# A change to a kernel

A Trainium2 kernel in raw Bass. Each change is traced through the code before it is run; then its result is given, and at the end why.

## The inputs

From the reference program:

~~~python
D_MODEL = 2048
BATCH = 1
SEQ = 512
DEPTH = 1
DEC_BATCH = 8
DEC_SEQ = 16
PAST_LEN = 512
CHUNK = 64
CONV_DIM = 1024
CONV_WIDTH = 31
DN_HEADS = 8
DN_DK = 128
DN_DV = 128
DN_KEY = DN_HEADS * DN_DK
DN_VAL = DN_HEADS * DN_DV
DN_CONV_WIDTH = 4
DN_CONV_CH = 2 * DN_KEY + DN_VAL
N_BRANCH = 2
PEER_HEADS = 8
PEER_QDIM = 256
PEER_HALF = PEER_QDIM // 2
N_KEYS = 128
N_EXPERTS = N_KEYS * N_KEYS
PEER_TOPK = 16
PEER_BLOCK = 64
EPS = 1e-6
IN_SPLITS = (2 * CONV_DIM, DN_CONV_CH, DN_HEADS, DN_HEADS, DN_VAL, N_BRANCH * D_MODEL)
IN_DIM = sum(IN_SPLITS)
kernel_name = 'streaming_conv_gdn_peer'
_drawn_inputs = setup_inputs
def setup_inputs(seed: int = 0) -> dict:
    key = jax.random.key(seed)
    ks = jax.random.split(key, 32)
    f32 = jnp.float32
    def nrm(k, shape, s):
        return jax.random.normal(k, shape, f32) * s
    L = DEPTH
    dt = jnp.exp(jax.random.uniform(ks[13], (L, DN_HEADS), f32, np.log(1e-3), np.log(1e-1)))
    return {
        'x_prompt': nrm(ks[0], (BATCH, SEQ, D_MODEL), 1.0),
        'x_sample': nrm(ks[1], (DEC_BATCH, DEC_SEQ, D_MODEL), 1.0),
        'state_conformer_conv': nrm(ks[2], (L, DEC_BATCH, CONV_WIDTH - 1, CONV_DIM), 0.5),
        'state_delta_conv': nrm(ks[3], (L, DEC_BATCH, DN_CONV_WIDTH - 1, DN_CONV_CH), 1.0),
        'state_delta': nrm(ks[4], (L, DEC_BATCH, DN_HEADS, DN_DK, DN_DV), 0.1),
        'norm_mix_g': 1.0 + nrm(ks[5], (L, D_MODEL), 0.02),
        'w_in': nrm(ks[6], (L, D_MODEL, IN_DIM), D_MODEL ** -0.5),
        'conv_dw_w': nrm(ks[7], (L, CONV_WIDTH, CONV_DIM), CONV_WIDTH ** -0.5),
        'conv_dw_b': nrm(ks[8], (L, CONV_DIM), 0.02),
        'conv_ln_g': 1.0 + nrm(ks[9], (L, CONV_DIM), 0.02),
        'conv_ln_b': nrm(ks[10], (L, CONV_DIM), 0.02),
        'conv_pw2': nrm(ks[11], (L, CONV_DIM, D_MODEL), CONV_DIM ** -0.5),
        'dn_conv_w': nrm(ks[12], (L, DN_CONV_WIDTH, DN_CONV_CH), DN_CONV_WIDTH ** -0.5),
        'dn_a_log': jnp.log(jax.random.uniform(ks[14], (L, DN_HEADS), f32, 1.0, 16.0)),
        'dn_dt_bias': dt + jnp.log(-jnp.expm1(-dt)),
        'dn_norm_g': 1.0 + nrm(ks[15], (L, DN_DV), 0.02),
        'dn_w_o': nrm(ks[16], (L, DN_VAL, D_MODEL), DN_VAL ** -0.5),
        'w_out': nrm(ks[17], (L, D_MODEL, D_MODEL), D_MODEL ** -0.5),
        'norm_ffn_g': 1.0 + nrm(ks[18], (L, D_MODEL), 0.02),
        'peer_w_q': nrm(ks[19], (L, D_MODEL, PEER_HEADS * PEER_QDIM), D_MODEL ** -0.5),
        'peer_sub_keys': nrm(ks[20], (L, PEER_HEADS, 2, N_KEYS, PEER_HALF), PEER_HALF ** -0.5),
        'peer_u': nrm(ks[21], (L, N_EXPERTS, D_MODEL), D_MODEL ** -0.5),
        'peer_v': nrm(ks[22], (L, N_EXPERTS, D_MODEL), 0.5),
        'norm_final_g': 1.0 + nrm(ks[23], (D_MODEL,), 0.02),
    }
def setup_inputs(seed=0):
    import zlib
    import numpy as np
    out = dict(_drawn_inputs(seed))
    spreads = {}
    factors = {'conv_ln_b': 8.201,
     'dn_norm_g': 9.749,
     'norm_final_g': 23.699,
     'conv_dw_b': 2.795,
     'conv_ln_g': 3.432,
     'norm_ffn_g': 2.727}
    for name, (base, spread) in spreads.items():
        noise = np.random.default_rng([zlib.crc32(name.encode()), seed]).standard_normal(out[name].shape)
        drawn = base * np.exp(spread * noise) if base else spread * noise
        out[name] = __import__('jax').numpy.asarray(drawn.astype(out[name].dtype))
    for name, factor in factors.items():
        out[name] = (out[name] * factor).astype(out[name].dtype)
    return out
~~~

## The kernel

This version passes the check below. Parts that the changes do not touch are left out, as marked.

~~~python
from contextlib import ExitStack
import concourse.bass as bass
from concourse import mybir
P = 128
D = 2048
NP_TOK = 512
NB, NT = 8, 16
T = NP_TOK + NB * NT
TILES = T // P
PT = NP_TOK // P
KD = D // P
CONV = 1024
CW = 31
NC = CONV // P
H = 8
DCW = 4
PH = 8
TOPK = 16
NK = 128
NE = NK * NK
HP = 2 * PH
SLOTS = PH * TOPK
EPS = 1e-6
LEVELS = 7
OCW = 256
NOC = D // OCW
F32 = mybir.dt.float32
F32R = mybir.dt.float32r
U32 = mybir.dt.uint32
ALU = mybir.AluOpType
ACT = mybir.ActivationFunctionType
X = mybir.AxisListType.X
PCOLS = {}
_o = 0
for _n, _w in (("mix_g", KD), ("conv_w", NC * CW), ("conv_b", NC), ("ln_g", NC), ("ln_b", NC),
               ("dconv_w", 3 * H * DCW), ("dn_g", 1), ("dt_bias", H), ("a_log", H)):
    PCOLS[_n] = (_o, _w)
    _o += _w
PW = _o
IDENT, ONES, TRI_P, TRI_S, BLK_S, LEV0 = range(6)
NCONST = LEV0 + LEVELS
KINDS = ("q", "k", "v", "gate", "glu")
QPAD = NP_TOK + DCW - 1 + NB * (NT + DCW - 1)
CPAD = NP_TOK + CW - 1 + NB * (NT + CW - 1)
QLEN = QPAD - (DCW - 1)
CLEN = CPAD - (CW - 1)
DT = 3
TD = DT * P
GT = TILES - DT
ET = 4
CHUNKS = NK // ET
SPLIT = 2
WHOLE = ET - SPLIT
UNIT = 8 * P
# ... lines 55 to 57 left out
SELW = (3 * DT + 2 * GT) * SLOTS
UW = 2 * UNIT
# ... lines 60 to 64 left out
def build(nc, x_prompt, x_sample, consts, params, conv_prefix, dconv_prefix, state_in, w_ba, w_first, w_units,
          keys, ffn_g, final_g, peer_u, peer_v, u_units, v_units,
          y_prompt, y_sample, conv_new_p, dconv_new_p, state_new_p, conv_new_s, dconv_new_s, state_new_s):
    with ExitStack() as ctx:
        first = ctx.enter_context(ExitStack())
        def sb(name, shape, dt=F32):
            return first.enter_context(nc.sbuf_tensor(name, shape, dt))
        dram = {n: nc.dram_tensor(n, shape, F32, kind="Internal").ap() for n, shape in (
            ("gates_T", (2 * KD, P, T)), ("qkv_dram", (3, P, H * T)), ("conv_dram", (P, NC * T)),
            ("x1_spill", (P, TILES * D)), ("xg_spill", (P, GT, D)), ("gates_dram", (NK, P, TD)))}
# ... lines 75 to 77 left out
        def sem(name):
            first_sems.append(first.enter_context(nc.semaphore(name)))
            return first_sems[-1]
        with ExitStack() as later:
            later.enter_context(nc.sbuf_tensor("first_const", [P, P], F32))
# ... lines 83 to 87 left out
        CT, QT, VT, KT, XHI, XLO, TM = 0, 5120, 10240, 15360, 20480, 30720, 40960
        HW = 8 * P
        RING = 5
        with ExitStack() as later:
            later.enter_context(nc.sbuf_tensor("first_below_vt", [P, VT], F32))
            hi5, lo5 = (later.enter_context(nc.sbuf_tensor(n, [P, RING, HW], F32R)) for n in ("hi5", "lo5"))
            xhi1, xlo1 = (later.enter_context(nc.sbuf_tensor(n, [P, KD, T], F32R)) for n in ("xhi1", "xlo1"))
        with ExitStack() as later:
            later.enter_context(nc.sbuf_tensor("first_below_kt", [P, KT], F32))
            hi2, lo2 = (later.enter_context(nc.sbuf_tensor(n, [P, 2, HW], F32R)) for n in ("hi2", "lo2"))
        KEEP = 20480
# ... lines 99 to 133 left out
        ld_par, ld_pre, ld_x = sem("ld_par"), sem("ld_pre"), [sem(f"ld_x{t}") for t in range(TILES)]
        pace = {e: sem(f"pace_{e}") for e in ("sp", "act", "pe", "dve", "pool")}
        ready0 = sem("ready0")
        msq, rsq, root, xscaled, xtr, xevac, x_hi, x_lo = (
            sem(n) for n in ("msq", "rsq", "root", "xscaled", "xtr", "xevac", "x_hi", "x_lo"))
        ba_mm, ba_act, ba_dve = sem("ba_mm"), sem("ba_act"), sem("ba_dve")
        a_link, d_link = sem("a_link"), sem("d_link")
        def wreg(eng, name, s, v):
            eng.wait_ge(s, v)
            eng.sem_inc(pace[name], 1)
        class Link:
            def __init__(self, eng, name, s, base=0, loop=False):
                self.eng, self.name, self.s, self.base, self.n, self.loop = eng, name, s, base, 0, loop
            def __call__(self, ins):
                self.n += 1
                ins.then_inc(self.s, 1)
                if self.loop:
                    wreg(self.eng, self.name, self.s, self.base + self.n)
                else:
                    self.eng.wait_ge(self.s, self.base + self.n)
# ... lines 154 to 156 left out
        raw_ld, hi_done, lo_done, unit_done = [sem(f"raw_ld{i}") for i in range(2)], sem("hi_done"), sem("lo_done"), sem("unit_done")
# ... lines 158 to 174 left out
        evac = {kd: sem(f"evac_{kd}") for kd in "qkv"}
        evac["gate"] = sem("evac_gate")
        conv_done = {kd: sem(f"conv_done_{kd}") for kd in "qkv"}
        silu_done = {kd: sem(f"silu_done_{kd}") for kd in "qkv"}
        stage_done = {kd: sem(f"stage_done_{kd}") for kd in "qkv"}
        prefix_done = {kd: sem(f"prefix_done_{kd}") for kd in "qkv"}
        prefix_done["c"], cstate_out = (ctx.enter_context(nc.semaphore(n)) for n in ("prefix_done_c", "cstate_out"))
        sq_done = {kd: sem(f"sq_done_{kd}") for kd in "qk"}
        mm_sum = {kd: sem(f"mm_sum_{kd}") for kd in "qk"}
        norm_root = {kd: sem(f"norm_root_{kd}") for kd in "qk"}
        norm_inv = {kd: sem(f"norm_inv_{kd}") for kd in "qk"}
        norm_done = {kd: sem(f"norm_done_{kd}") for kd in "qk"}
        qkv_st = {kd: sem(f"qkv_st_{kd}") for kd in "qkv"}
        glu_done, cconv_done, cconv_out = sem("glu_done"), sem("cconv_done"), sem("cconv_out")
        dve_loop = sem("dve_loop")
# ... lines 190 to 201 left out
        ln_sum, ln_mean, ln_cent, ln_sq, ln_root, ln_scaled, ln_out = (
            sem(n) for n in ("ln_sum", "ln_mean", "ln_cent", "ln_sq", "ln_root", "ln_scaled", "ln_out"))
        ln_sqmm, c_st = sem("ln_sqmm"), sem("c_st")
# ... lines 205 to 213 left out
        dd = {n: sem(f"dd_{n}") for n in (
# ... lines 215 to 217 left out
        dd_link_d = sem("dd_link_d")
        kqv_ld, st_out = sem("kqv_ld"), sem("st_out")
        s1_ld, s2_ld = [sem(f"s1_ld{i}") for i in range(3)], [sem(f"s2_ld{i}") for i in range(5)]
        gate_mm, gate_act, gate_st = sem("gate_mm"), sem("gate_act"), sem("gate_st")
        gate_out = at(CT + 4096, T)
        out_done, next_ld = sem("out_done"), sem("next_ld")
# ... lines 224 to 229 left out
        def _(sp):
            def load(n, place):
                sp.dma_start(raw_w(place), w_first[bass.ds(n, 1)].rearrange("a p n -> p (a n)")).then_inc(raw_ld[place % 2], 16)
            def store(row, wait, u):
                wait(gate_act, u * 2 + 2)
                sp.dma_start(gates_T[bass.ds(row, 1)].rearrange("a p n -> p (a n)"), gate_out).then_inc(gate_st, 16)
# ... lines 236 to 272 left out
            with sp.Fori(0, PT) as t:
                def wait(s, val):
                    wreg(sp, "sp", s, val)
                for u in range(GTILE):
# ... lines 277 to 279 left out
                    store(t * GTILE + (GLN - H + u), wait, t * GTILE + (GLN + u))
# ... lines 281 to 293 left out
            def late_store(u):
                store(U0 + u - H, wait, U0 + u)
# ... lines 296 to 345 left out
            for r in range(2):
                sp.dma_start(at(MRING + r * D, D), w_units[r]).then_inc(next_ld, 16)
# ... lines 348 to 572 left out
        def _(act):
# ... lines 574 to 603 left out
            for s in ("v", "k"):
                act.sem_inc(silu_done[s], 1)
            for s in qkv_st.values():
                act.sem_inc(s, 16)
# ... lines 608 to 619 left out
            act.sem_inc(ba_act, 1)
            act.sem_inc(norm_root["q"], 1)
# ... lines 622 to 639 left out
            def iteration(c, wait, more):
# ... lines 641 to 651 left out
                else:
                    wait(unit_done, NPROJ - 4)
                    high(NPROJ, NPROJ, lambda s, v: wait(s, min(v, NPROJ - 4) if s is unit_done else v))
# ... lines 655 to 657 left out
                else:
                    wait(unit_done, NPROJ - 3)
                    high(NPROJ + 1, NPROJ + 1, lambda s, v: wait(s, min(v, NPROJ - 3) if s is unit_done else v))
# ... lines 661 to 884 left out
        def _(v):
# ... lines 886 to 893 left out
            def mean_square(t):
                v.wait_ge(ld_x[t], 16)
                v.tensor_tensor_reduce(out=at(CT, D), in0=xin[:, t, :], in1=xin[:, t, :], scale=1.0 / D, scalar=EPS,
                                       op0=ALU.mult, op1=ALU.add, accum_out=small[:, 8 + t:9 + t]).then_inc(msq, 1)
                v.wait_ge(root, t + 1)
                v.reciprocal(small[:, 24 + t:25 + t], small[:, 16 + t:17 + t]).then_inc(rsq, 1)
            def evac_x(n):
# ... lines 901 to 905 left out
                v.tensor_tensor(xraw[t % 2][:, 8 * half:8 * half + 8, :], ps8(n % 3),
                                mixg[:, 8 * half:8 * half + 8].unsqueeze(2).to_broadcast([P, 8, P]), ALU.mult).then_inc(xevac, 1)
            def low_x(n):
# ... lines 909 to 911 left out
                v.tensor_tensor(xlo1[:, k8, cols], xraw[t % 2][:, k8, :], xhi1[:, k8, cols].bitcast(F32), ALU.subtract).then_inc(x_lo, 1)
            def low(n, place, wait):
                wait(hi_done, n + 1)
                v.tensor_tensor(lo_w(place), raw_w(place), hi_w(place).bitcast(F32), ALU.subtract).then_inc(lo_done, 1)
# ... lines 916 to 938 left out
            for s in (*conv_done.values(), glu_done, cconv_done):
                v.sem_inc(s, 1)
            for s in norm_done.values():
                v.sem_inc(s, 1)
            v.sem_inc(norm_root["k"], 1)
# ... lines 944 to 947 left out
            v.sem_inc(ba_dve, 1)
# ... lines 949 to 954 left out
            def iteration(c, wait, more):
                n = [0]
                def mark(ins):
                    n[0] += 1
                    ins.then_inc(dve_loop, 1)
# ... lines 960 to 962 left out
                def tap(i, kd, j, before):
# ... lines 964 to 968 left out
                    ins = v.scalar_tensor_tensor(dst, pad[:, j:j + QLEN], wc, dst, ALU.mult, ALU.add)
                    if j < DCW - 1:
                        return mark(ins)
                    ins.then_inc(conv_done[kd], 1)
# ... lines 973 to 982 left out
                if more:
                    low(c * 10 + 10, 10, wait)
                    low(c * 10 + 11, 11, wait)
# ... lines 986 to 989 left out
                for j in range(DCW):
                    bv = tap(2, "v", j, bv)
                    if j == 0 and more:
                        low(c * 10 + 12, 12, wait)
                if more:
                    low(c * 10 + 13, 13, wait)
# ... lines 996 to 1013 left out
                for j in range(CW):
# ... lines 1015 to 1026 left out
                    if more and j % 5 == 2:
                        low(c * 10 + (14 + j // 5), 14 + j // 5, wait)
# ... lines 1029 to 1034 left out
                v.tensor_tensor(fullc[:, NP_TOK:T].rearrange("p (b w) -> p b w", b=NB), sa, sb1, ALU.add).then_inc(cconv_out, 1)
                v.sem_inc(cconv_done, 1)
# ... lines 1037 to 1041 left out
            v.tensor_tensor(cT, cT, mean, ALU.subtract).then_inc(ln_cent, 1)
# ... lines 1043 to 1049 left out
            def delta(t, streams, w, tot, gsrc, bsrc, lk, cols):
# ... lines 1051 to 1055 left out
                v.sem_inc(dd["init"], 1)
# ... lines 1057 to 1063 left out
                v.sem_inc(dd["gexp_in"], 1)
# ... lines 1065 to 1086 left out
                for l in range(lev):
# ... lines 1088 to 1094 left out
                    for g in range(2):
                        hs = slice(4 * g, 4 * g + 4)
                        if l < lev - 1:
# ... lines 1098 to 1100 left out
                            v.tensor_tensor(tb[:, hs, :], tb[:, hs, :], ps8(2)[:, hs, :], ALU.subtract).then_inc(dd["t"], 1)
# ... lines 1102 to 1106 left out
                        v.tensor_tensor(ttb[:, hs, :], ttb[:, hs, :], ps8(3)[:, hs, :], ALU.subtract).then_inc(dd["tt"], 1)
# ... lines 1108 to 1115 left out
                v.tensor_tensor(vc, vc, tb, ALU.subtract).then_inc(dd["r2"], 1)
# ... lines 1117 to 1124 left out
                v.sem_inc(dd["oss"], 1)
# ... lines 1126 to 1128 left out
                if not streams:
                    w(dd["sup"], tot(1, 1))
                    lk(v.tensor_tensor(st_p, st_p, bc(smalld[:, 64:72]), ALU.mult))
                    v.tensor_tensor(st_p, st_p, ps8(3), ALU.add).then_inc(dd["snew"], 2)
                    w(dd["snew"], tot(2, 2))
                else:
# ... lines 1135 to 1137 left out
                    for h in range(H):
# ... lines 1139 to 1142 left out
                        v.tensor_tensor(dmb, atl[:, h, :].unsqueeze(1).to_broadcast([P, NB, P]),
                                        bmask[:, NT - 1::NT].unsqueeze(2).to_broadcast([P, NB, P]), ALU.mult).then_inc(dd["dm"], 1)
# ... lines 1145 to 1148 left out
                        v.tensor_tensor(st_h, st_h, ps8(3), ALU.add).then_inc(dd["snew"], 2)
# ... lines 1150 to 1157 left out
            v.sem_inc(ready0, 1)
# ... lines 1159 to 1168 left out
        def _(pool):
            def low(n):
                pool.wait_ge(hi_done, n + 1)
                if n < NPROJ + 2:
                    pool.wait_ge(unit_done, n - 2)
                pool.tensor_tensor(lo_w(n), raw_w(n), hi_w(n).bitcast(F32), ALU.subtract).then_inc(lo_done, 1)
            def iteration(c, wait, more):
# ... lines 1176 to 1197 left out
            for s in stage_done.values():
                pool.sem_inc(s, 1)
# ... lines 1200 to 1206 left out
        class Stage:
            def __init__(self, name):
                self.name, self.mem, self.sems = name, ctx.enter_context(ExitStack()), []
                self.pace = {e: self.sem(f"pace_{e}") for e in ("sp", "act", "pe", "dve", "pool")}
                self.run = ctx.enter_context(ExitStack())
            def sb(self, name, shape, dt=F32):
                return self.mem.enter_context(nc.sbuf_tensor(f"{self.name}_{name}", shape, dt))
            def sem(self, name):
                self.sems.append(self.mem.enter_context(nc.semaphore(f"{self.name}_{name}")))
                return self.sems[-1]
            def count(self, eng, name, s, v):
                eng.wait_ge(s, v)
                eng.sem_inc(self.pace[name], 1)
# ... lines 1220 to 1244 left out
        first.close()
# ... lines 1246 to 1250 left out
        sel = ctx.enter_context(nc.sbuf_tensor("sel", [P, SELW], F32))
        st = Stage("d")
        MN, EN, QN = KD, 2 * NOC, HP
        ring = [at(KT + i * D, UW) for i in range(2)]
        nsm = st.sb("nsm", [P, 4, TILES])
        iota_i, iota16 = st.sb("iota_i", [P, TOPK], mybir.dt.int32), st.sb("iota16", [P, TOPK])
        with ExitStack() as early:
            mhi, mlo = (early.enter_context(nc.sbuf_tensor(f"d_{n}", [P, KD, T], F32R)) for n in ("mhi", "mlo"))
            whi, wlo = (early.enter_context(nc.sbuf_tensor(f"d_{n}", [P, 2, UW], F32R)) for n in ("whi", "wlo"))
        cz, of = cT, oT
        mring = [at(MRING + r * UW, UW) for r in range(2)]
        gin = [at(VT + i * 2 * T, 2, T) for i in range(2)]
# ... lines 1263 to 1269 stand in the diff
                n *= d
            for s in spans:
                if s[1] - s[0] >= n:
                    break
            s[0] += n
            w = keep[:, s[0] - n:s[0]]
            if len(dims) == 3:
                return w.rearrange("p (a b c) -> p a b c", a=dims[0], b=dims[1])
            return w if len(dims) == 1 else w.rearrange("p (a b) -> p a b", a=dims[0])
        XC = -(-(VT - KD * TD) // TD)
        keyT = at(VT, HP, NK)
        qh = area(T)
        sc = [area(TILES, P) for _ in range(2)]
        gate, ex = area(TILES, TOPK), area(TILES, TOPK)
        sc2 = area(TILES, P)
        stop_, itop = area(2, TILES, TOPK), area(2, TILES, TOPK)
        itop_u = area(2, TILES, TOPK).bitcast(U32)
        chosen = sel[:, 0:3 * DT * SLOTS].rearrange("p (t a s) -> p a t s", a=3, s=SLOTS)
        gidx = sel[:, 3 * DT * SLOTS:(3 * DT + GT) * SLOTS].rearrange("p (a s) -> p a s", s=SLOTS).bitcast(U32)
        ggate = sel[:, (3 * DT + GT) * SLOTS:].rearrange("p (a s) -> p a s", s=SLOTS)
        NCAND = 5 * TOPK
        NS = TILES * TOPK
        cand, cand2 = area(TILES, NCAND), area(TILES, NCAND)
        stf = area(TILES, TOPK)
# ... lines 1294 to 1300 stand in the diff
        gin_ld = [st.sem(f"gin_ld{i}") for i in range(2)]
        m_mm, mg_t, mg_out, m_hi, m_lo = (st.sem(n) for n in ("m_mm", "mg_t", "mg_out", "m_hi", "m_lo"))
        w_hi, w_lo, w_done, wo_mm, wo_add, xr_ld, g_ld = (
            st.sem(n) for n in ("w_hi", "w_lo", "w_done", "wo_mm", "wo_add", "xr_ld", "g_ld"))
        n_sq, n_root, n_rs, n_done, n_tr, n_hi, n_lo, spill_done, eps_set, xlo_free = (
            st.sem(n) for n in ("n_sq", "n_root", "n_rs", "n_done", "n_tr", "n_hi", "n_lo", "spill_done", "eps_set", "xlo_free"))
# ... lines 1307 to 1312 stand in the diff
        TR_BANK = (3, 0, 3, 0, 3, 0, 1, 2, 3, 2)
        ADDED = NOC * TILES
        def rows_of(x, t, half):
            return x[:, half * 8:half * 8 + 8, t * P:(t + 1) * P]
        @block.sync
        def _(sp, st=st):
            def load(n, r):
                sp.dma_start(ring[r], w_units[bass.ds(n, 1)].rearrange("a p n -> p (a n)")).then_inc(unit_ld[r], 16)
            def merge_load(n, r):
                sp.dma_start(mring[r], w_units[bass.ds(n, 1)].rearrange("a p n -> p (a n)")).then_inc(m_ld[r], 16)
            def gates(n, slot):
                for j in range(2):
                    sp.dma_start(gin[slot][:, j, :], gates_T[bass.ds(n + j * KD, 1)].rearrange("a p n -> p (a n)")).then_inc(gin_ld[slot], 16)
            sp.dma_start(cz.rearrange("p c t -> p (c t)"), conv_dram).then_inc(cz_ld, 16)
            for k in range(2):
                gates(k, k)
                load(MN + k, k)
            with sp.Fori(0, MN // 2 - 1) as i:
                for r in range(2):
                    st.count(sp, "sp", m_mm, 2 * i + r + 1)
                    merge_load(2 * i + (r + 2), r)
                    st.count(sp, "sp", mg_out, 2 * i + r + 1)
                    gates(2 * i + (r + 2), r)
            sp.wait_ge(m_mm, MN)
            sp.dma_start(x1[:, 0:PT, :], x_prompt.rearrange("(t p) d -> p t d", p=P)).then_inc(xr_ld, 16)
            sp.dma_start(x1[:, PT, :], x_sample).then_inc(xr_ld, 16)
            sp.wait_ge(mg_out, MN)
            sp.dma_start(gain, ffn_g).then_inc(g_ld, 16)
            with sp.Fori(0, EN // 2) as i:
                for r in range(2):
                    st.count(sp, "sp", w_lo, 2 * i + r + 1)
                    load(2 * i + (MN + 2 + r), r)
            for t in range(TILES):
                sp.wait_ge(wo_add, TILES * (NOC - 1) + t + 1 + TILES)
                sp.dma_start(x1_spill[:, t * D:(t + 1) * D], x1[:, t, :]).then_inc(x1_out[t], 16)
# ... lines 1348 to 1356 stand in the diff
        @block.tensor
        def _(pe, st=st):
            def branch(r, j):
                w3 = mring[r].rearrange("p (k c) -> p k c", c=P)
                x = of if j else cz
                for k in range(8):
                    for o, c in TCOLS:
                        m = pe.matmul(ps[2 * r + j][:, o:o + c.stop - c.start], w3[:, 8 * j + k, :], x[:, k, c], start=k == 0, stop=k == 7)
                return m
            for r in range(2):
                branch(r, 1)
            pe.wait_ge(cz_ld, 16)
            for r in range(2):
                branch(r, 0).then_inc(m_mm, 1)
            with pe.Fori(1, MN // 2) as i:
                for r in range(2):
                    st.count(pe, "pe", m_ld[r], 16 * i)
                    st.count(pe, "pe", mg_out, 2 * i + r - 1)
                    branch(r, 0)
                    branch(r, 1).then_inc(m_mm, 1)
            def weights(kh):
                return tuple(w[:, kh, :].rearrange("p (k c) -> p k c", k=8) for w in (whi, wlo))
            def high(t, kh, wh):
                for k in range(8):
                    for x in (mhi, mlo):
                        m = pe.matmul(oc_bank(t), x[:, 8 * kh + k, t * P:(t + 1) * P], wh[:, k, :], start=kh == 0 and k == 0 and x is mhi, stop=False)
            def low(t, kh, wl):
                for k in range(8):
                    m = pe.matmul(oc_bank(t), mhi[:, 8 * kh + k, t * P:(t + 1) * P], wl[:, k, :], start=False, stop=kh == 1 and k == 7)
                return m
            pe.sem_inc(w_done, 2)
            pe.wait_ge(m_lo, 8)
            pe.wait_ge(mg_out, MN)
            with pe.Fori(0, NOC - 1) as oc:
                for kh in range(2):
                    wh, wl = weights(kh)
                    st.count(pe, "pe", w_hi, 2 * oc + kh + 1)
                    if kh:
                        pe.wait_ge(m_lo, MN)
                    for t in range(TILES):
                        if kh == 0:
                            st.count(pe, "pe", wo_add, oc * TILES + t + 1)
                        high(t, kh, wh)
                    st.count(pe, "pe", w_lo, 2 * oc + kh + 1)
                    for t in range(TILES):
                        m = low(t, kh, wl)
# ... lines 1403 to 1406 left out
                    else:
                        st.count(pe, "pe", wo_mm, oc * TILES + TILES)
                        pe.sem_inc(w_done, 1)
# ... lines 1410 to 1425 left out
            for t in range(TILES):
                pe.wait_ge(wo_add, (NOC - 1) * TILES + t + 1)
                for kh in range(2):
                    wh, wl = weights(kh)
                    pe.wait_ge(w_hi, EN - 1 + kh)
                    high(t, kh, wh)
                    pe.wait_ge(w_lo, EN - 1 + kh)
                    m = low(t, kh, wl)
# ... lines 1434 to 1438 left out
            def scores(j, r):
                st.count(pe, "pe", q_evac, j + 1)
                st.count(pe, "pe", s_evac, j + 1)
# ... lines 1442 to 1445 left out
            def query_rows(r, cols, k0, k1, lows):
                wh, wl = (w[:, r, :].rearrange("p (k c) -> p k c", c=P) for w in (whi, wlo))
                for k in range(k0, k1):
                    for w, x in ((wl, mhi),) if lows else ((wh, mhi), (wh, mlo)):
                        for o, c in cols:
                            m = pe.matmul(ps[r][:, o:o + c.stop - c.start], w[:, k, :], x[:, k, c],
                                          start=not lows and k == 0 and x is mhi, stop=lows and k == KD - 1)
                return m
            def query(i, r, first):
                j = 2 * i + r
                st.count(pe, "pe", w_hi, j + (EN + 1))
                if not first:
                    st.count(pe, "pe", q_evac, j - 1)
                query_rows(r, TCOLS, 0, 4, False)
                if first:
# ... lines 1461 to 1467 stand in the diff
            query_rows(0, TCOLS[:1], 0, KD, False)
            pe.wait_ge(w_lo, EN + 1)
            query_rows(0, TCOLS[:1], 0, KD, True)
            transpose(4)
            pe.wait_ge(n_lo, 2 * TILES)
            query_rows(0, TCOLS[1:], 0, KD, False)
            query_rows(0, TCOLS[1:], 0, KD, True).then_inc(q_mm, 1)
            query(0, 1, True)
            with pe.Fori(1, QN // 2) as i:
                for r in range(2):
                    query(i, r, False)
            scores(QN - 1, 1)
        @block.scalar
        def _(act, st=st):
            def merged(n):
                st.count(act, "act", mg_out, n + 1)
                act.activation(mhi[:, bass.ds(n, 1), :].rearrange("p a t -> p (a t)"), mrow, ACT.Copy).then_inc(m_hi, 1)
            def weight(m, r):
                st.count(act, "act", unit_ld[r], 8 * m + (16 - 8 * r))
                if type(m) is int:
                    act.wait_ge(m_mm, MN - 1 + r)
                st.count(act, "act", w_done, m + 1)
                act.activation(whi[:, r, :], ring[r], ACT.Copy).then_inc(w_hi, 1)
            with act.Fori(0, MN - 1) as n:
                merged(n)
            weight(0, 0)
            merged(MN - 1)
            weight(1, 1)
            with act.Fori(1, EN // 2) as i:
                for r in range(2):
                    weight(2 * i + r, r)
            def square(t):
# ... lines 1500 to 1502 left out
                act.activation(nsm[:, 2, t:t + 1], nsm[:, 0, t:t + 1], ACT.Sqrt, bias=nsm[:, 1, 0:1], scale=1.0 / D).then_inc(n_root, 1)
# ... lines 1504 to 1507 left out
            def query_weight(j, r):
                st.count(act, "act", unit_ld[r], 8 * j + (8 * EN + 16 - 8 * r))
                if type(j) is int:
                    act.wait_ge(wo_mm, NOC * TILES)
                else:
                    st.count(act, "act", q_mm, j - 1)
                act.activation(whi[:, r, :], ring[r], ACT.Copy).then_inc(w_hi, 1)
# ... lines 1515 to 1527 left out
            act.sem_inc(s_evac, 2)
# ... lines 1529 to 1554 left out
        def _(v, st=st):
            v.memset(nsm[:, 0, :], 0.0).then_inc(eps_set, 1)
            v.memset(nsm[:, 1, :], EPS).then_inc(eps_set, 1)
            with v.Fori(0, MN // 2) as i:
                for r in range(2):
# ... lines 1560 to 1562 left out
                    for j in range(2):
                        g3 = gin[r][:, j, :].rearrange("p (a b) -> p a b", a=2)
                        v.tensor_tensor(g3, g3, halves(ps[2 * r + j][:]), ALU.mult).then_inc(mg_t, 1)
                    st.count(v, "dve", mg_t, 4 * i + 2 * r + 2)
                    v.tensor_tensor(mrow, gin[r][:, 0, :], gin[r][:, 1, :], ALU.add).then_inc(mg_out, 1)
                    st.count(v, "dve", mg_out, n + 1)
                    st.count(v, "dve", m_hi, n + 1)
                    lo, hi = (w[:, bass.ds(n, 1), :].rearrange("p a t -> p (a t)") for w in (mlo, mhi))
                    v.tensor_tensor(lo, mrow, hi.bitcast(F32), ALU.subtract).then_inc(m_lo, 1)
                    st.count(v, "dve", m_lo, n + 1)
            v.sem_inc(wo_add, TILES)
            v.wait_ge(xr_ld, 32)
            def add(oc, t):
                st.count(v, "dve", wo_mm, oc * TILES + t + 1)
                part = x1[:, t, bass.ds(oc * OCW, OCW)]
                v.tensor_tensor(part, part, oc_bank(t), ALU.add).then_inc(wo_add, 1)
            with v.Fori(0, NOC - 1) as oc:
                for t in range(TILES):
                    add(oc, t)
# ... lines 1582 to 1588 left out
            def low_rows(t):
                for half in range(2):
                    v.wait_ge(n_hi, 2 * t + half + 1)
                    v.tensor_tensor(rows_of(mlo, t, half), ps8(TR_BANK[2 * t + half]), rows_of(mhi, t, half).bitcast(F32), ALU.subtract).then_inc(n_lo, 1)
            add(NOC - 1, 0)
            for t in range(1, TILES):
                add(NOC - 1, t)
# ... lines 1596 to 1601 left out
            v.sem_inc(tk_done, 2)
            v.memset(gate, 0.0).then_inc(sel_pre, 1)
            v.wait_ge(spill_done, 16)
            def top_half(h, q, link):
                st.count(v, "dve", s_evac, 2 * h + q + 3)
                for t in range(TILES):
                    ins = v.max(stop_[:, q, t, 0:8], sc[q][:, t, :])
                link(ins)
                for t in range(TILES):
                    v.max_index(itop_u[:, q, t, 0:8], stop_[:, q, t, 0:8], sc[q][:, t, :])
                    ins = v.match_replace(sc2[:, t, :], stop_[:, q, t, 0:8], sc[q][:, t, :], -3.0e38)
                link(ins)
                for t in range(TILES):
                    ins = v.max(stop_[:, q, t, 8:16], sc2[:, t, :])
                link(ins)
                for t in range(TILES):
                    ins = v.max_index(itop_u[:, q, t, 8:16], stop_[:, q, t, 8:16], sc2[:, t, :])
                link(ins)
                v.sem_inc(tk_done, 1)
            def candidates(link):
                v.tensor_copy(itop, itop_u)
                for o, a0, na, nb in ((0, 0, 2, 16), (32, 2, 2, 8), (48, 4, 4, 4), (64, 8, 8, 2)):
                    ins = v.tensor_tensor(cand[:, :, o:o + na * nb].rearrange("p t (a b) -> p t a b", a=na),
                                          stop_[:, 0, :, a0:a0 + na].unsqueeze(3).to_broadcast([P, TILES, na, nb]),
                                          stop_[:, 1, :, 0:nb].unsqueeze(2).to_broadcast([P, TILES, na, nb]), ALU.add)
                link(ins)
                pt = pos.rearrange("p (t k) -> p t k", t=TILES)
                for t in range(TILES):
                    ins = v.max(stf[:, t, 0:8], cand[:, t, :])
                link(ins)
                for t in range(TILES):
                    v.max_index(pt[:, t, 0:8], stf[:, t, 0:8], cand[:, t, :])
                    ins = v.match_replace(cand2[:, t, :], stf[:, t, 0:8], cand[:, t, :], -3.0e38)
                link(ins)
                for t in range(TILES):
                    ins = v.max(stf[:, t, 8:16], cand2[:, t, :])
                link(ins)
# ... lines 1639 to 1645 stand in the diff
                link(v.tensor_tensor(wide, full, group, ALU.logical_shift_left))
                v.tensor_scalar(digit[:, 0, :], wide, 5, None, ALU.logical_shift_right)
                link(v.tensor_scalar(narrow, wide, 31, None, ALU.bitwise_and))
# ... lines 1649 to 1665 stand in the diff
                g3 = got.rearrange("p q (t k) -> p q t k", t=TILES)
                for q in range(2):
                    v.tensor_copy(chosen[:, q, :, slots], g3[:, q, 0:DT, :])
                v.scalar_tensor_tensor(gidx[:, :, slots], g3[:, 0, DT:, :], float(NK), g3[:, 1, DT:, :], ALU.mult, ALU.add)
                link(v.tensor_reduce(red, ex, X, ALU.add))
# ... lines 1671 to 1689 stand in the diff
        def _(pool, st=st):
            pool.iota(iota_i[:], pattern=[[1, TOPK]], base=0, channel_multiplier=0).then_inc(iota_st, 1)
            pool.wait_ge(iota_st, 1)
            pool.tensor_copy(iota16[:], iota_i[:]).then_inc(iota_st, 1)
            with pool.Fori(0, EN // 2) as i:
                for r in range(2):
# ... lines 1696 to 1705 stand in the diff
        def sem2(name):
            return ctx.enter_context(nc.semaphore(name))
        whi, wlo = sb2("whi", [P, 2, UNIT], F32R), sb2("wlo", [P, 2, UNIT], F32R)
        aT = sb2("aT", [P, 2 * WHOLE, TD])
        ahi, vhi = sb2("ahi", [P, 2 * SPLIT, TD], F32R), sb2("vhi", [P, 2, 2 * SPLIT * P], F32R)
        rows2 = keep[:, 2 * KD * TD:2 * KD * TD + 2 * GT * D]
        x1g = rows2[:, 0:GT * D].rearrange("p (t d) -> p t d", t=GT)
        xg = rows2[:, GT * D:2 * GT * D].rearrange("p (t d) -> p t d", t=GT)
        chosen2 = sel[:, 0:3 * DT * SLOTS].rearrange("p (a s) -> p a s", s=SLOTS)
        gidx2 = sel[:, 3 * DT * SLOTS:(3 * DT + GT) * SLOTS].rearrange("p (a s) -> p a s", s=SLOTS).bitcast(U32)
        ggate2 = sel[:, (3 * DT + GT) * SLOTS:].rearrange("p (a s) -> p a s", s=SLOTS)
        gbuf, hbuf = sb2("gbuf", [P, 2, TD]), sb2("hbuf", [P, 2, TD])
        work = sb2("work", [P, KD * TD + 4 * D + 4 * UNIT])
        def wk(off, *dims):
            n = 1
            for d in dims:
                n *= d
            w = work[:, off:off + n]
            if len(dims) == 2:
                w = w.rearrange("p (a b) -> p a b", a=dims[0])
            return w
        ROWS, RAW = KD * TD, KD * TD + 4 * D
        accT = wk(0, KD, TD)
        urow = [wk(ROWS + i * D, D) for i in range(2)]
        vrow = [wk(ROWS + (2 + i) * D, D) for i in range(2)]
        uraw = [wk(RAW + i * UNIT, UNIT) for i in range(2)]
        vraw = [wk(RAW + (2 + i) * UNIT, UNIT) for i in range(2)]
        stage = [wk(0, NK, GTOK), wk(ROWS + D, NK, GTOK)]
# ... lines 1734 to 1737 left out
        fin_dense = keep[:, 0:DT * D].rearrange("p (t d) -> p t d", t=DT)
        fin_gain, fin_junk = keep[:, DT * D:(DT + 1) * D], keep[:, (DT + 1) * D:(DT + 2) * D]
# ... lines 1740 to 1744 left out
        pace2 = {e: sem2(f"pace2_{e}") for e in ("sp", "act", "pe", "dve", "pool")}
        def wait_count(eng, name, s, v):
            eng.wait_ge(s, v)
            eng.sem_inc(pace2[name], 1)
# ... lines 1749 to 1763 left out
        f_eps, f_tr, f_add, f_ld, f_ready, f_sq, f_root, f_rs, f_y, f_out = (
            sem2("f_" + n) for n in ("eps", "tr", "add", "ld", "ready", "sq", "root", "rs", "y", "out"))
# ... lines 1766 to 1795 left out
        def _(sp):
# ... lines 1797 to 1817 left out
            def phase(c, par, ut, vt, has_u):
                if is_first(c):
# ... lines 1820 to 1829 left out
                    sp.dma_start(rows2[:, 0:GT * D], x1_spill[:, DT * D:]).then_inc(x1g_ld, 16)
# ... lines 1831 to 1842 left out
            sp.dma_start(fin_dense.rearrange("p t d -> p (t d)"), x1_spill[:, 0:DT * D]).then_inc(f_ld, 16)
# ... lines 1844 to 1849 left out
        def _(pe):
# ... lines 1851 to 1855 left out
            pe.sem_inc(g_mm, 2)
            pe.sem_inc(unit_free, 2)
            pe.sem_inc(v_mm, 4)
# ... lines 1859 to 1932 left out
        def _(act):
            act.sem_inc(g_evac, 2)
            act.sem_inc(gelu_done, 2)
# ... lines 1936 to 1942 left out
            def high_pre(m):
                act.wait_ge(pre_ld[m % PRE], 16 * (m // PRE) + 16)
                act.wait_ge(unit_free, m + 1)
                act.activation(whi[:, m % 2, :], pre[m % PRE], ACT.Copy).then_inc(hi_done, 1)
# ... lines 1947 to 1976 left out
            def high(n, r, ld):
                wait_count(act, "act", un_ld[r], ld)
                wait_count(act, "act", unit_free, n + 1)
                act.activation(whi[:, r, :], uraw[r], ACT.Copy).then_inc(hi_done, 1)
# ... lines 1981 to 1989 left out
            def high_v(n, r, ld, last=None):
                if last is None:
                    wait_count(act, "act", vn_ld[r], ld)
                else:
                    act.wait_ge(vl_ld[last % 4], 16 * (last // 4) + 16)
# ... lines 1995 to 2003 left out
            def root(i):
# ... lines 2005 to 2007 left out
                act.activation(fin_small[:, 1, i:i + 1], fin_small[:, 0, i:i + 1], ACT.Sqrt, bias=fin_eps[:, 0:1], scale=1.0 / D).then_inc(f_root, 1)
            def phase(c, par, ut, vt, has_u):
                first = is_first(c)
# ... lines 2011 to 2044 left out
        def _(v):
# ... lines 2046 to 2051 left out
            v.sem_inc(a_done, 2)
            v.sem_inc(lo_done, 2)
            v.wait_ge(iota_ready, 2)
            iota_b = iota_k[:].unsqueeze(1).to_broadcast([P, GB, NK])
            def group(q, r):
                tok, late = bass.ds(q * GB, GB), bass.ds(q * GB + GB // 2, GB // 2)
                wait_count(v, "dve", g_mm, q + 1)
                v.tensor_tensor(oneh[r][1], iota_b, selT[:, 0, tok].unsqueeze(2).to_broadcast([P, GB, NK]), ALU.is_equal).then_inc(oh_row, 1)
# ... lines 2060 to 2062 left out
                v.tensor_tensor(part, part, selT[:, 2, late].unsqueeze(2).to_broadcast([P, GB // 2, NK]), ALU.mult).then_inc(oh_key, 1)
            def low_pre(n, slot, r):
                wait_count(v, "dve", hi_done, n + 1)
                v.tensor_tensor(wlo[:, r, :], pre[slot], whi[:, r, :].bitcast(F32), ALU.subtract).then_inc(lo_done, 1)
# ... lines 2067 to 2095 left out
            v.sem_inc(a_done, WHOLE)
            for e in range(SPLIT):
                v.wait_ge(a_hi, e + 1)
                v.tensor_tensor(alo[:, e, :], aT[:, WHOLE + e, :], ahi[:, e, :].bitcast(F32), ALU.subtract).then_inc(a_done, 1)
            v.sem_inc(v_add, 4)
            v.sem_inc(u_used, 2)
            v.sem_inc(v_used, 2)
            v.sem_inc(gcoef, 1)
            v.wait_ge(xg_ld, 16)
            def low(n, r):
                wait_count(v, "dve", hi_done, n + 1)
                v.tensor_tensor(wlo[:, r, :], uraw[r], whi[:, r, :].bitcast(F32), ALU.subtract).then_inc(lo_done, 1)
# ... lines 2108 to 2114 left out
            def low_a(n, r, slot):
                wait_count(v, "dve", a_hi, n + 1)
                v.tensor_tensor(alo[:, slot, :], hbuf[:, r, :], ahi[:, slot, :].bitcast(F32), ALU.subtract).then_inc(a_done, 1)
            def low_v(n, r, last=None):
# ... lines 2119 to 2121 left out
                v.tensor_tensor(lo, raw, hi.bitcast(F32), ALU.subtract).then_inc(vlo_done, 1)
            def add(n, d, first):
# ... lines 2124 to 2128 left out
                else:
                    v.tensor_tensor(accT[:, d:d + 2, :], accT[:, d:d + 2, :], src, ALU.add).then_inc(v_add, 2)
# ... lines 2131 to 2135 left out
            def gather_add(c, j, t, tail=False):
# ... lines 2137 to 2142 left out
                v.scalar_tensor_tensor(x1g[:, t, :], row, act_w2[:, j:j + 1], x1g[:, t, :], ALU.mult, ALU.add).then_inc(v_used, 1)
# ... lines 2144 to 2149 left out
            def phase(c, par, ut, vt, has_u):
                first = is_first(c)
                for j in range(NU):
                    if not has_u and j == 0:
                        v.wait_ge(v_used, CHUNKS // GT * GRP + 2)
                        v.sem_inc(f_ready, 1)
# ... lines 2156 to 2174 left out
                    v.tensor_tensor_reduce(out=row, in0=row, in1=xg[:, ut, :], scale=1.0, scalar=0.0, op0=ALU.mult,
                                           op1=ALU.add, accum_out=hid[:, j:j + 1]).then_inc(u_used, 1)
# ... lines 2177 to 2194 left out
            def dense(t):
                for half in range(2):
                    v.wait_ge(f_tr, 2 * t + half + 1)
                    rows = fin_dense[:, t, half * 1024:(half + 1) * 1024]
                    v.tensor_tensor(rows, rows, ps[(2 * t + half) % 4][:], ALU.add).then_inc(f_add, 1)
                v.wait_ge(f_add, 2 * t + 2)
                v.sem_inc(f_ready, 1)
# ... lines 2202 to 2218 left out
            v.sem_inc(f_ready, 1)
# ... lines 2220 to 2222 left out
        def _(pool):
            pool.iota(iota_i2[:], pattern=[[1, NK]], base=0, channel_multiplier=0).then_inc(iota_ready, 1)
# ... lines 2225 to 2232 left out
            def phase(c, par, ut, vt, has_u):
                first = is_first(c)
                last = type(c) is int and c == CHUNKS
# ... lines 2236 to 2277 left out
def kernel(**inp):
# ... lines 2279 to 2306 left out
    ins = {
# ... lines 2308 to 2347 left out
~~~

## The check

Each version is built for the chip and then run in the instruction-level simulator with its race detector on. The run must end, and the outputs must be finite and agree with the reference within bounds. A version can fail by a data race, a semaphore race, a deadlock, NaN or inf, wrong values, a read of memory that it has not written, or a refusal by the build. The simulator fills memory that was never written with NaN and refuses most reads of bytes that still belong to an earlier tile.

## Change 1, to the kernel above

~~~diff
--- before.py
+++ after.py
@@ -1263,7 +1263,7 @@
         mrow = at(VT + 4 * T, T)
         x1 = at(CT, TILES, D)
         gain, junk = (at(VT + i * D, D) for i in range(2))
-        spans = [[VT + D, KT], [KT + 2 * UW, KEEP], [D * DT + 640, VT]]
+        spans = [[VT + D, KT], [KT + 2 * UW, KEEP], [D * DT, VT]]
         def area(*dims):
             n = 1
             for d in dims:
@@ -1294,7 +1294,9 @@
         pos, group, full, wide, narrow = (area(NS).bitcast(U32) for _ in range(5))
         digit = area(2, NS).bitcast(U32)
         digitf, got = area(2, NS), area(2, NS)
-        oh = [area(NS, TOPK) for q in range(2)]
+        oh = area(2 * NS, TOPK)
+        ohm = oh.rearrange("p (g k) a -> p g k a", k=TOPK)
+        itops = itop.rearrange("p q t a -> p (q t) a")
         red = area(TILES)
         unit_ld = [st.sem(f"unit_ld{i}") for i in range(2)]
         cz_ld, m_ld = st.sem("cz_ld"), [st.sem(f"m_ld{i}") for i in range(2)]
@@ -1307,6 +1309,7 @@
         x1_out = [st.sem(f"x1_out{t}") for t in range(TILES)]
         q_mm, key_ld, q_evac, s_mm, s_evac, tk_done, tk_link, sel_pre, sel_exp, iota_st, selected = (
             st.sem(n) for n in ("q_mm", "key_ld", "q_evac", "s_mm", "s_evac", "tk_done", "tk_link", "sel_pre", "sel_exp", "iota_st", "selected"))
+        low_done, digits_done, got_done, ex_link = (st.sem(n) for n in ("low_done", "digits_done", "got_done", "ex_link"))
         block = st.block()
         def oc_bank(t):
             return ps[t // 2][:, (t % 2) * 512:(t % 2) * 512 + OCW]
@@ -1348,9 +1351,12 @@
             sp.wait_ge(n_done, TILES)
             sp.dma_start(keyT.rearrange("p a b -> p (a b)"), keys).then_inc(key_ld, 16)
             sp.dma_start(xg_spill, x1[:, DT:, :]).then_inc(spill_done, 16)
-            with sp.Fori(0, QN // 2 - 1) as i:
+            for r in range(2):
+                sp.wait_ge(w_lo, EN + r + 1)
+                load(MN + EN + 2 + r, r)
+            with sp.Fori(1, QN // 2 - 1) as i:
                 for r in range(2):
-                    st.count(sp, "sp", w_lo, 2 * i + (EN + r + 1))
+                    st.count(sp, "sp", low_done, 2 * i + (r - 1))
                     load(2 * i + (MN + EN + 2 + r), r)
             sp.wait_ge(spill_done, 16)
             sp.wait_ge(selected, 1)
@@ -1461,7 +1467,10 @@
                     pe.wait_ge(key_ld, 16)
                 scores(j - 1, 1 - r)
                 query_rows(r, TCOLS, 4, KD, False)
-                st.count(pe, "pe", w_lo, j + (EN + 1))
+                if first:
+                    pe.wait_ge(w_lo, EN + 2)
+                else:
+                    st.count(pe, "pe", low_done, j - 1)
                 query_rows(r, TCOLS, 0, KD, True).then_inc(q_mm, 1)
             pe.wait_ge(w_hi, EN + 1)
             pe.wait_ge(n_lo, 6)
@@ -1639,7 +1648,7 @@
                 for t in range(TILES):
                     ins = v.max_index(pt[:, t, 8:16], stf[:, t, 8:16], cand2[:, t, :])
                 link(ins)
-            def expert(h, link):
+            def digits(h, link):
                 v.tensor_tensor(gate, stf, stf[:, :, 0:1].to_broadcast([P, TILES, TOPK]), ALU.subtract).then_inc(sel_pre, 1)
                 v.tensor_scalar(group, pos, 4, None, ALU.logical_shift_right)
                 link(v.tensor_scalar(full, pos, 15, 16, ALU.bitwise_and, ALU.bitwise_or))
@@ -1649,17 +1658,11 @@
                 link(v.tensor_tensor(narrow, narrow, group, ALU.logical_shift_right))
                 link(v.tensor_scalar(digit[:, 1, :], narrow, 15, None, ALU.bitwise_and))
                 link(v.tensor_copy(digitf, digit))
-                for q in range(2):
-                    ins = v.tensor_tensor(oh[q], iota16[:].unsqueeze(1).to_broadcast([P, NS, TOPK]),
-                                          digitf[:, q, :].unsqueeze(2).to_broadcast([P, NS, TOPK]), ALU.is_equal)
-                link(ins)
-                for q in range(2):
-                    o4 = oh[q].rearrange("p (t k) a -> p t k a", t=TILES)
-                    ins = v.tensor_tensor(o4, o4, itop[:, q].unsqueeze(2).to_broadcast([P, TILES, TOPK, TOPK]), ALU.mult)
-                link(ins)
-                for q in range(2):
-                    ins = v.tensor_reduce(got[:, q, :], oh[q], X, ALU.add)
-                link(ins)
+            def expert(link):
+                link(v.tensor_tensor(oh, iota16[:].unsqueeze(1).to_broadcast([P, 2 * NS, TOPK]),
+                                     digitf.rearrange("p q s -> p (q s)").unsqueeze(2).to_broadcast([P, 2 * NS, TOPK]), ALU.is_equal))
+                link(v.tensor_tensor(ohm, ohm, itops.unsqueeze(2).to_broadcast([P, 2 * TILES, TOPK, TOPK]), ALU.mult))
+                link(v.tensor_reduce(got.rearrange("p q s -> p (q s)"), oh, X, ALU.add))
             def store(h, link):
                 st.count(v, "dve", sel_exp, h + 2)
                 slots = bass.ds(h * TOPK, TOPK)
@@ -1671,19 +1674,38 @@
                 link(v.reciprocal(red, red))
                 v.tensor_tensor(chosen[:, 2, :, slots], ex[:, 0:DT, :], red[:, 0:DT].unsqueeze(2).to_broadcast([P, DT, TOPK]), ALU.mult)
                 link(v.tensor_tensor(ggate[:, :, slots], ex[:, DT:, :], red[:, DT:].unsqueeze(2).to_broadcast([P, GT, TOPK]), ALU.mult))
-            with v.Fori(0, PH) as h:
+            def low(j, r):
+                st.count(v, "dve", w_hi, j + (EN + 1))
+                v.tensor_tensor(wlo[:, r, :], ring[r], whi[:, r, :].bitcast(F32), ALU.subtract).then_inc(low_done, 1)
+            def head(h, base, count):
+                first, last = type(h) is int and h == 0, type(h) is int and h == PH - 1
                 n = [0]
                 def link(ins):
                     n[0] += 1
                     ins.then_inc(tk_link, 1)
-                    st.count(v, "dve", tk_link, h * NHL + n[0])
-                NHL = 2 * 4 + 5 + 9 + 3
+                    st.count(v, "dve", tk_link, base + n[0])
                 top_half(h, 0, link)
+                if not last:
+                    low(h * 2 + 2, 0)
                 top_half(h, 1, link)
+                if not first:
+                    st.count(v, "dve", got_done, h)
+                    store(h - 1, link)
                 candidates(link)
-                expert(h, link)
-                store(h, link)
-                assert n[0] == NHL, n[0]
+                digits(h, link)
+                if last:
+                    expert(link)
+                    store(h, link)
+                else:
+                    v.sem_inc(digits_done, 1)
+                    low(h * 2 + 3, 1)
+                assert n[0] == count, n[0]
+            NFH = 2 * 4 + 5 + 6
+            NHL = NFH + 3
+            head(0, 0, NFH)
+            with v.Fori(1, PH - 1) as h:
+                head(h, h * NHL + (NFH - NHL), NHL)
+            head(PH - 1, (PH - 1) * NHL + NFH - NHL, NHL + 6)
             v.sem_inc(xlo_free, 1)
             v.tensor_copy(xlo[:, 0:XC // 2, :], mlo[:, 0:XC // 2, 0:TD]).then_inc(selected, 1)
         @block.gpsimd
@@ -1696,10 +1718,20 @@
                     st.count(pool, "pool", w_hi, 2 * i + r + 1)
                     st.count(pool, "pool", w_done, 2 * i + r + 1)
                     pool.tensor_tensor(wlo[:, r, :], ring[r], whi[:, r, :].bitcast(F32), ALU.subtract).then_inc(w_lo, 1)
-            with pool.Fori(0, QN // 2) as i:
-                for r in range(2):
-                    st.count(pool, "pool", w_hi, 2 * i + (EN + r + 1))
-                    pool.tensor_tensor(wlo[:, r, :], ring[r], whi[:, r, :].bitcast(F32), ALU.subtract).then_inc(w_lo, 1)
+            for r in range(2):
+                pool.wait_ge(w_hi, EN + r + 1)
+                pool.tensor_tensor(wlo[:, r, :], ring[r], whi[:, r, :].bitcast(F32), ALU.subtract).then_inc(w_lo, 1)
+            with pool.Fori(0, PH - 1) as h:
+                def link(ins, k):
+                    ins.then_inc(ex_link, 1)
+                    st.count(pool, "pool", ex_link, h * 5 + k)
+                st.count(pool, "pool", digits_done, h + 1)
+                link(pool.tensor_tensor(oh, iota16[:].unsqueeze(1).to_broadcast([P, 2 * NS, TOPK]),
+                                        digitf.rearrange("p q s -> p (q s)").unsqueeze(2).to_broadcast([P, 2 * NS, TOPK]), ALU.is_equal), 1)
+                link(pool.tensor_tensor(ohm, ohm, itops.unsqueeze(2).to_broadcast([P, 2 * TILES, TOPK, TOPK]), ALU.mult), 2)
+                for i, w in enumerate((8, 4, 2)):
+                    link(pool.tensor_tensor(oh[:, :, 0:w], oh[:, :, 0:w], oh[:, :, w:2 * w], ALU.add), 3 + i)
+                pool.tensor_tensor(got.rearrange("p q (s o) -> p (q s) o", o=1), oh[:, :, 0:1], oh[:, :, 1:2], ALU.add).then_inc(got_done, 1)
         st.end()
         def sb2(name, shape, dt=F32):
             return ctx.enter_context(nc.sbuf_tensor(name, shape, dt))
~~~

### Trace

1. Hunks in order.
- `spans`: the third span starts at `D * DT` = 6144 instead of 6784.
- `oh` becomes one [P,160,16] area, with view `ohm`; `itops` is a view of `itop`.
- New semaphores: `low_done`, `digits_done`, `got_done`, `ex_link`.
- sp: query units 2 and 3 are loaded on `w_lo`, later ones on `low_done`.
- pe: query 1 waits `w_lo` EN+2, later ones `low_done` j-1.
- dve: `expert` is split into `digits` and `expert(link)`, which now covers both halves at once.
- dve: `low` is added, and `head` delays `store` by one head. Heads 0 and 7 are peeled.
- pool: it makes only the lows of units 0 and 1, then runs the one-hot work for heads 0 to 6.

2. Space in `keep`, in columns.
- Span 0 (12288 to 15360) takes qh 640, sc 1280, gate and ex 160, sc2 640, stop_ and itop 320. It ends at 15328, and red (5) fits there too.
- Span 1 (19456 to 20480) takes itop_u 160 and cand, cand2 800, ending at 20416.
- Span 2 now takes stf at 6144, the five U32 arrays 6224 to 6624, digit to 6784, digitf to 6944, got to 7104, oh 7104 to 9664. That is below VT = 10240.
- The old start would end at 10304, 64 columns into `keyT`. The new one does not, so the move removes an overlap.

3. Who owned 6144 to 6784 before? It is the start of `x1` tile 3, which runs to 8192. The old areas from 6784 lay in that same tile. The first write there is `stf`, after `v.wait_ge(spill_done, 16)`. `gate`, set to zero before that wait, is in span 0. No printed name addresses 6144 to 6784 other than `x1` and the `xlo` copy made at the end. The left-out act lines cannot be checked. Closed on what is printed.

4. Views. `ohm` is [P,10,16,16] and row g = q*5+t. `itops.unsqueeze(2)` is [P,10,1,16] broadcast, with the same g order. `digitf` flattened is q*80+t*16+k, which matches. The pool folds 16 to 8, 4, 2 and 1. Its inputs [0:w] and [w:2w] are disjoint, and the output equals in0 exactly. One of 16 values is nonzero, so the sum is exact. `got` viewed as [P,160,1] matches `oh[:, :, 0:1]`. Every operand is fp32 and in SBUF; the Trainium skill's PSUM page says that GpSimd cannot touch PSUM. The skill lists no ban on `is_equal` on that engine.

5. Link counts. `top_half` has 4 links, twice; candidates has 5. `digits` has full, wide, narrow, narrow, digit 1, digitf = 6. `store` has reduce, reciprocal, ggate = 3.
- Head 0: 19 = NFH.
- Heads 1 to 6: 22 each. Head 1 base is 22-3 = 19, head 2 base 41, head 6 base 129.
- Head 7: base 154+19-22 = 151 = 19+6*22. Its count is 8+3+5+6+3+3 = 28 = NHL+6. The asserts hold.
- Pool `ex_link`: five per head, base 5h. The sixth operation carries `got_done`.

6. Low parts, by unit j. Dve makes `low(2,0)`, `low(3,1)` in head 0, up to 14 and 15 in head 6: 14 increments, unit j being the (j-1)th. PE waits `low_done` j-1: query 2 waits 1, query 15 waits 14. Sp loads unit 2i+2+r after `low_done` 2i+r-1, which is unit 2i+r, the previous holder of `ring[r]`. For i=1, r=0: unit 4 after 1 (unit 2). For i=6, r=1: unit 15 after 12 (unit 13). Right.

7. Can dve overwrite `wlo[:, r]` while PE still reads it for unit j-2? `low` waits `w_hi` j+EN+1. Act's `query_weight` gave that after `q_mm` j-1, so query j-2 with its low matmuls is complete. The same wait covers the load into `ring[r]`, since act waited for `unit_ld`. Closed. For units 0 and 1, pool waits `w_hi` EN+1 and EN+2, issued after `wo_mm` NOC*TILES.

8. Deadlock: dve sits at `low(2h+2, 0)` before `top_half(h, 1)`. `w_hi` for unit 2h+2 needs query 2h finished and the unit loaded; both precede this point. Could act, in its left-out order, put something needing a later dve step first? Scores 2h+1 are issued inside query 2h+2, after PE's wait on that same `w_hi`. Evacuating them, and hence the exponential of head h, cannot precede the `w_hi` in a program that already passes. Earlier exponentials depend on `digits` of earlier heads, already done.

9. At `low(2h+3, 1)`, `digits(h)` has already raised `sel_pre`, so an exponential of head h placed earlier on act is satisfied. Scores 2h+2 follow PE's wait for that `w_hi`, so act cannot need them first. Query 2h+2 has its low part by then. In head 7, scores 14 are issued inside query 15, whose `low_done` 14 came from head 6. No cycle.

10. Dve against pool. Pool starts head h at `digits_done` h+1, raised after the link on `digitf`; `itop` was written earlier and links followed it. In head h+1, `top_half` writes `itop_u`, stop_ and sc2, none read by pool. `got_done` h+1 is then waited before `candidates` rewrites `itop` and before `digits` rewrites `digitf`. Pool writes `got` again only after the next `digits_done`, which follows `store` and its links. Its last read of `oh` is covered by the same round trip. For head 7, `got_done` 7 is waited before dve writes `oh`.

11. Same-engine read on pool: `iota16` is written by a pool `tensor_copy`, and pool waits only `iota_st` 1. The GPSIMD page says consecutive Pool instructions are not a barrier. A copy under this name is needed by dve as well, whose old `expert` also read `iota16`; the wait that orders it must be in left-out lines. `digits_done` from dve then carries the order to pool, and before that pool passes EN+2 weight units. The line itself is not printed, so a small doubt remains.

12. Delayed `store`. `store(h-1)` waits `sel_exp` h+1 and reads `ex` and `got` of head h-1. `digits(h)` writes `gate` only afterwards, so neither `gate` nor `ex` is overwritten early. `store` does not read `stf`. Slots are (h-1)*16, ending with 96 and 112: every head is stored once. `xlo_free` is raised after the last link, when pool has been idle since `got_done` 7.

13. Weighing. Counts, spans, views and handshakes all close. The riskiest new access is pool reading `itop` and `digitf` and writing `oh` while dve runs the next head; `st.count(v, "dve", got_done, h)` before `candidates` closes it. The remaining doubts are left-out lines: the `iota_st` wait and any hidden user of 6144 to 6784 or of higher `w_lo` values. The forecast is a pass.

Verdict before the run: it passes the check (chance of passing: 82 in 100).

### Result

The version was refused by the build.

~~~text
AssertionError: tensor_tensor on nc.gpsimd: is_equal with in0 dt.float32, in1 dt.float32 and out dt.float32 has no Pool-engine datapath: with a floating-point out the Pool engine runs only pow, or add, subtract and mult on floating-point inputs (neuron-cc: NCC_IBIR766 "the Pool engine only supports pow/add/subtract/mult for float TensorTensor", or NCC_IXCG966 / NCC_IXCG083 when in0 is a 32- or 64-bit integer); use nc.vector.tensor_tensor
  line 2367, in kernel: build(nc, *args)
  line 1711, in build: @block.gpsimd
  line 1729, in _: link(pool.tensor_tensor(oh, iota16[:].unsqueeze(1).to_broadcast([P, 2 * NS, TOPK]),
~~~

## Trying a fix

The build refuses the first `pool.tensor_tensor` of the new head loop: `is_equal` with fp32 inputs and an fp32 output has no Pool datapath, which for floating point runs only pow, add, subtract and mult. Lines 1711 and 1729 of the message give the block and the call. Step 4 took the missing ban for permission. The change set the fault off by moving the comparison from `v` to `pool`. A repair can build `oh` on another engine, keeping order with pool. Ending `digits` with the comparison on `v` does so: `got_done` h is waited earlier in head h, and the comparison's link precedes `digits_done`. Pool keeps the mult and four adds, all permitted. `digits` then has seven links, the last head's `expert` two, and `ex_link` four per head.

~~~diff
--- before.py
+++ after.py
@@ -1659,7 +1659,7 @@
                 link(v.tensor_scalar(digit[:, 1, :], narrow, 15, None, ALU.bitwise_and))
                 link(v.tensor_copy(digitf, digit))
-            def expert(link):
                 link(v.tensor_tensor(oh, iota16[:].unsqueeze(1).to_broadcast([P, 2 * NS, TOPK]),
                                      digitf.rearrange("p q s -> p (q s)").unsqueeze(2).to_broadcast([P, 2 * NS, TOPK]), ALU.is_equal))
+            def expert(link):
                 link(v.tensor_tensor(ohm, ohm, itops.unsqueeze(2).to_broadcast([P, 2 * TILES, TOPK, TOPK]), ALU.mult))
                 link(v.tensor_reduce(got.rearrange("p q s -> p (q s)"), oh, X, ALU.add))
@@ -1701,10 +1701,10 @@
                     low(h * 2 + 3, 1)
                 assert n[0] == count, n[0]
-            NFH = 2 * 4 + 5 + 6
+            NFH = 2 * 4 + 5 + 7
             NHL = NFH + 3
             head(0, 0, NFH)
             with v.Fori(1, PH - 1) as h:
                 head(h, h * NHL + (NFH - NHL), NHL)
-            head(PH - 1, (PH - 1) * NHL + NFH - NHL, NHL + 6)
+            head(PH - 1, (PH - 1) * NHL + NFH - NHL, NHL + 5)
             v.sem_inc(xlo_free, 1)
             v.tensor_copy(xlo[:, 0:XC // 2, :], mlo[:, 0:XC // 2, 0:TD]).then_inc(selected, 1)
@@ -1725,11 +1725,9 @@
                 def link(ins, k):
                     ins.then_inc(ex_link, 1)
-                    st.count(pool, "pool", ex_link, h * 5 + k)
+                    st.count(pool, "pool", ex_link, h * 4 + k)
                 st.count(pool, "pool", digits_done, h + 1)
-                link(pool.tensor_tensor(oh, iota16[:].unsqueeze(1).to_broadcast([P, 2 * NS, TOPK]),
-                                        digitf.rearrange("p q s -> p (q s)").unsqueeze(2).to_broadcast([P, 2 * NS, TOPK]), ALU.is_equal), 1)
-                link(pool.tensor_tensor(ohm, ohm, itops.unsqueeze(2).to_broadcast([P, 2 * TILES, TOPK, TOPK]), ALU.mult), 2)
+                link(pool.tensor_tensor(ohm, ohm, itops.unsqueeze(2).to_broadcast([P, 2 * TILES, TOPK, TOPK]), ALU.mult), 1)
                 for i, w in enumerate((8, 4, 2)):
-                    link(pool.tensor_tensor(oh[:, :, 0:w], oh[:, :, 0:w], oh[:, :, w:2 * w], ALU.add), 3 + i)
+                    link(pool.tensor_tensor(oh[:, :, 0:w], oh[:, :, 0:w], oh[:, :, w:2 * w], ALU.add), 2 + i)
                 pool.tensor_tensor(got.rearrange("p q (s o) -> p (q s) o", o=1), oh[:, :, 0:1], oh[:, :, 1:2], ALU.add).then_inc(got_done, 1)
         st.end()
~~~

Pool's head loop now runs only mult and add on fp32, so the named refusal cannot recur. Head 0 has 20 links, heads 1 to 6 have 23, and head 7 has 28, which is NHL + 5; its base is 158. `oh` passes from `v` to pool by `digits_done` and back by `got_done`. Space is unchanged. The refusal came before anything ran, so a second fault, likely around left-out lines or 6144 to 6784, could still show. Chance of passing: 80 in 100.

The patched version passed the check.

The run confirms that the comparison builds on the Vector engine and that the mult, the folding adds and the revised link counts pass together; the patched version was not run on a chip. It cures the fault for the check. It gives up one part of the change: heads 0 to 6 no longer compare on Pool, so that step's overlap with the next head is lost. No other printed Pool comparison needs mending.

## Why change 1 failed

The deciding rule is a limit on Pool's arithmetic, stated by the build itself: whether an operation is allowed there depends on the operation together with its dtypes, not only on where the operands lie. Before the change both comparisons were issued as `v.tensor_tensor` in `expert`, and Pool's printed `tensor_tensor` lines only subtracted floats, so none of them met the limit.

On a chip. The build refuses this version, so no program exists and nothing reaches a chip.

The trace in hindsight. Step 4 went wrong. It closed the operand check on the absence of a rule: it tested memory and dtype, but assumed that an ALU operation legal on the Vector engine is legal on Pool. The printed code offered a warning: every printed Pool `tensor_tensor` of the passing version uses `ALU.subtract` on floats, and every `is_equal` printed in that version is issued on `v`. That does not prove the ban, but the comparison on Pool had no printed passing line behind it, so it deserved to be the riskiest item in step 13 instead of the `itop` handshake.

Step 3's remark that the old areas from 6784 lay in `x1` tile 3 is too narrow: by step 2 they ran to 10304, past the end of tile 4 at 10240. The error is harmless to the spill argument, because the spill of `x1[:, DT:, :]` covers both tiles. Step 3 is also wrong that no printed name besides `x1` and the `xlo` copy addresses 6144 to 6784: `fin_gain`, which is `keep[:, DT * D:(DT + 1) * D]`, covers 6144 to 8192. That name is defined only after `st.end()`, so it is no earlier owner of the columns. Step 4's words that the output equals in0 hold for the three adds in the loop; the last add writes `got`. The link counts of step 5 recount correctly for the version traced: 19, 22 and 28. The handshake of step 10 still carries `oh` between the two engines in the patched version, which passed. Step 11's doubt about Pool reading `iota16` no longer applies in the patched version, where the head loop on Pool does not read it.

To carry over. When a change puts a `tensor_tensor` on Pool, check the ALU operation together with the input and output dtypes, not only the memory: with a float output the build accepts there only pow, or add, subtract and mult on float inputs, so a comparison such as `is_equal` is refused.
